# A change to a kernel

A Trainium2 kernel in raw Bass. Each change is traced through the code before it is run; then its result is given, and at the end why.

## The inputs

From the reference program:

~~~python
D_MODEL = 1024
BATCH = 1
SEQ = 256
DEPTH = 1
N_MIXERS = 4
RMS_EPS = 1e-6
N_MOD = 6
SB_HEADS = 16
SB_HEAD_DIM = D_MODEL // SB_HEADS
SB_QBLOCK = 128
GLA_HEADS = 4
GLA_DK = D_MODEL // (2 * GLA_HEADS)
GLA_DV = D_MODEL // GLA_HEADS
GLA_GATE_RANK = 16
GLA_GATE_TAU = 16.0
GLA_CHUNK = 64
GLA_IN = 2 * GLA_HEADS * GLA_DK + 2 * GLA_HEADS * GLA_DV + GLA_GATE_RANK
CONV_WIDTH = 3
DIL_PATTERNS = ((128, 1), (512, 4), (2048, 16))
DIL_GROUPS = len(DIL_PATTERNS)
DIL_HEADS = 8
DIL_HEAD_DIM = 64
DIL_QBLOCK = 128
MOE_GROUPS = 4
MOE_PER_GROUP = 8
MOE_EXPERTS = MOE_GROUPS * MOE_PER_GROUP
MOE_TOPK = 2
MOE_D_FF = D_MODEL // 2
MOE_BLOCK = 128
N_SB = (DEPTH + 3) // N_MIXERS
N_GLA = (DEPTH + 2) // N_MIXERS
N_CONV = (DEPTH + 1) // N_MIXERS
N_DIL = DEPTH // N_MIXERS
DEPTH_2 = 2
HEAD_DIM = 64
Q_BLOCK = 128
NEG_INF = -1e30
A_HEADS = 8
A_LATENT = 256
IDX_HEADS = 8
IDX_DIM = 64
TOPK_MAX = 256
B_HEADS = 4
C_HEADS = 16
REL_BUCKETS = 32
REL_MAX_DIST = 128
PEER_HEADS = 8
def setup_inputs(seed=0):
    out = dict(first_inputs(seed))
    for name, value in second_inputs(seed + 1).items():
        if name != "x":
            out[name + "_2"] = value
    return out
def setup_inputs(seed=0):
    import zlib
    import numpy as np
    out = dict(_drawn_inputs(seed))
    spreads = {}
    factors = {'ada_b': 3.432,
     'norm_g': 3.775,
     'moe_b_grp': 8.0,
     'moe_b_exp': 8.0,
     'norm_mix_2': 5.2,
     'norm_ffn_2': 4.685,
     'norm_final_2': 2.81,
     'a_kv_norm_2': 8.0,
     'b_subln_2': 8.0}
    for name, (base, spread) in spreads.items():
        noise = np.random.default_rng([zlib.crc32(name.encode()), seed]).standard_normal(out[name].shape)
        drawn = base * np.exp(spread * noise) if base else spread * noise
        out[name] = __import__('jax').numpy.asarray(drawn.astype(out[name].dtype))
    for name, factor in factors.items():
        out[name] = (out[name] * factor).astype(out[name].dtype)
    return out
~~~

## The kernel

This version passes the check below. Parts that the changes do not touch are left out, as marked.

~~~python
import math
from contextlib import ExitStack
import concourse.bass as bass
from concourse import mybir
F32 = mybir.dt.float32
BF16 = mybir.dt.bfloat16
U32 = mybir.dt.uint32
I32 = mybir.dt.int32
ALU = mybir.AluOpType
ACT = mybir.ActivationFunctionType
AX_X = mybir.AxisListType.X
P = 128
# ... lines 13 to 24 left out
MAPW = 3 * P
# ... lines 26 to 82 left out
def two_block_kernel(nc, I, out):
    with ExitStack() as ctx:
# ... lines 85 to 88 left out
        ps = ctx.enter_context(nc.psum_tensor("psum", [P, 8, HALF], F32))
# ... lines 90 to 94 left out
        ident = sb("ident", [P, P])
# ... lines 96 to 101 left out
        before = sb("before", [P, P])
        ident_16 = sb("ident_16", [P, P], BF16)
        ahead_add = sb("ahead_add", [P, P], BF16)
        causal_add = sb("causal_add", [P, MAPW])
# ... lines 106 to 265 left out
        NORM = {"mix1": (0, 0, 0), "moe": (1, 0, 3), "even": (2, 1, 0), "peer0": (3, 1, 3), "odd": (4, 2, 0), "peer1": (5, 2, 3)}
# ... lines 267 to 371 left out
        WEIGH_SECOND = (4, 3)
# ... lines 373 to 464 left out
        def _(sp):
# ... lines 466 to 480 left out
            def load_mixer(stage, first, pieces, begun=0):
                n = first
                for i, (j, g) in enumerate(groups_of(stage)):
                    if i >= begun:
                        load_group(j, g)
                    for _ in range(pieces[i]):
# ... lines 487 to 598 left out
            for i, (n, g) in enumerate(groups_of("odd")):
# ... lines 600 to 610 left out
                for _ in range((0, 0, 3, 5, 5, 3, 0, 0, 0)[i]):
# ... lines 612 to 624 left out
        def _(pool):
            step = stepper(pool, pool_step)
            step(pool.memset(ident[:, :], 0.0))
            step(pool.affine_select(out=ident[:, :], in_=ident[:, :], compare_op=ALU.not_equal, fill=1.0,
# ... lines 629 to 634 left out
            step(pool.memset(causal_add[:, :], 0.0))
# ... lines 636 to 639 left out
            step(pool.tensor_copy(ident_16[:, :], ident[:, :]))
# ... lines 641 to 643 left out
            step(pool.affine_select(out=diag_blocks(causal_add[:, :]), in_=diag_blocks(causal_add[:, :]),
# ... lines 645 to 678 left out
        def _(act):
# ... lines 680 to 798 left out
            def take_row(stage, bank):
                act.wait_ge(named("row_made"), ROW_TURN[stage])
                act.activation(row[:, :], ps[:, bank:bank + 2, :].rearrange("p b n -> p (b n)"), ACT.Copy).then_inc(row_loaded, 16)
# ... lines 802 to 831 left out
            def moe_pass(p):
                def take_xe(j, h):
                    act.wait_ge(named("xe_psum"), p * 2 * QUADS + 2 * j + h + 1)
                    bank = 7 if (j, h) == (0, 1) else 4
                    act.activation(xe[j % 2][:, 4 * h:4 * h + 4, :].rearrange("p k s -> p (k s)"), ps[:, bank, :],
# ... lines 837 to 934 left out
            def peer(stage):
# ... lines 936 to 944 left out
                def copy_tok(b):
                    act.wait_ge(named("ht_psum"), 4 * (L + 1) + b + 1)
                    bank = 4 + b if b < 2 else 2 * (groups_here[1][0] % 2) + b - 2
                    act.activation(h_tok[:, b // 2, (b % 2) * HALF:(b % 2 + 1) * HALF], ps[:, bank, :],
# ... lines 949 to 1002 left out
                def gelus(first, count):
                    last = L * T + first + count - 1
# ... lines 1005 to 1007 left out
                    cols = slice(first % BODY, first % BODY + count)
# ... lines 1009 to 1097 left out
        def _(pe):
            def project(n, g, pauses={}):
# ... lines 1100 to 1115 left out
                elif g["kind"] in "TW":
                    cols += IDX_HEADS if g["kind"] == "W" else 0
                    for t in range(NT):
                        for k in range(nk):
                            before_row(k)
                            last = pe.matmul(ps[:, b + t, 0:cols], src[:, k, t * P:(t + 1) * P], w[:, k, 0:cols],
                                             start=(k == 0), stop=(k == nk - 1), skip_group_check=bool(pauses))
# ... lines 1123 to 1126 left out
                        before_row(k)
                        last = pe.matmul(ps[:, b, 0:T], w[:, k, 0:P], src[:, k, :], start=(k == 0), stop=(k == nk - 1))
                else:
                    for k in range(nk):
                        before_row(k)
                        last = pe.matmul(ps[0:cols, b, 0:T], w[:, k, 0:cols], src[:, k, :],
                                         start=(k == 0), stop=(k == nk - 1))
                last.then_inc(proj_done, 1)
            def odd_scores(p):
                pe.wait_ge(named("pair_added"), PAIR_BASE["odd"] + p)
                pe.wait_ge(proj_out, groups_of("odd")[2 if p < PAIRS_OF // 2 else 4][0] + 1)
                for side in range(2):
                    q, k = map_q(2 * p + side)
                    pe.matmul(ps[:, 4 + side, 0:P], q[:, 0:P], k[:, 0:P], start=True, stop=False, skip_group_check=True)
                for side in range(2):
                    q, k = map_q(2 * p + side)
                    last = pe.matmul(ps[:, 4 + side, P:MAPW], q[:, P:T], k[:, 0:T], start=False, stop=True, skip_group_check=True)
                last.then_inc(named("pair_scored"), 1)
            def turn_first(q):
                pe.wait_ge(named("pair_normed"), PAIR_BASE["odd"] + 2 * q + 2)
                for j in range(4):
                    last = pe.transpose(ps[:, TURN_FIRST[q], j * P:(j + 1) * P], forget_maps[:, 4 * q + j, 0:P], ident[:, :])
                last.then_inc(named("pair_turned"), 1)
            def weigh_first(q):
                pe.wait_ge(named("turned_out"), FIRST_AT + q + 1)
                for h in range(4 * q, 4 * q + 4):
                    lo, p = HEAD * (h % 2), h // 2
                    last = pe.matmul(ps[lo:lo + HEAD, WEIGH_FIRST[p // 4], p % 4 * P:(p % 4 + 1) * P], v_tok[:, 0, h * HEAD:(h + 1) * HEAD],
                                     first_pT[:, h, :], start=True, stop=True, skip_group_check=True)
                last.then_inc(named("pair_weighed"), 1)
            def turn_second(p):
                if p >= 2:
                    pe.wait_ge(named("turned_out"), SECOND_AT + p - 1)
                for j in range(4):
                    last = pe.transpose(ps[:, TURN_SECOND[p % 2], j * P:(j + 1) * P],
                                        forget_maps[:, 2 * p + j // 2, (1 + j % 2) * P:(2 + j % 2) * P], ident[:, :])
                last.then_inc(named("pair_turned"), 1)
            def weigh_second(p):
                pe.wait_ge(named("turned_out"), SECOND_AT + p + 1)
                bank, at = WEIGH_SECOND[p // 4], p % 4 * P
                for c in range(2):
                    for side in range(2):
                        lo, h = HEAD * side, 2 * p + side
                        last = pe.matmul(ps[lo:lo + HEAD, bank, at:at + P], v_tok[:, c, h * HEAD:(h + 1) * HEAD],
                                         second_pT[p % 2][:, side, c * P:(c + 1) * P], start=(c == 0), stop=(c == 1), skip_group_check=True)
                last.then_inc(named("pair_weighed"), 1)
            def transpose_tile(stage, t):
                pe.wait_ge(xn_low, 2 * ROOTED[stage] + t + 1)
                pe.wait_ge(xn_high, 2 * ROOTED[stage] + t + 1)
                for half in range(2):
                    bank = turned_bank(stage, t, half)
                    for k in range(4):
                        last = pe.transpose(ps[:, bank, k * P:(k + 1) * P], xn[:, t, (4 * half + k) * P:(4 * half + k + 1) * P],
                                            ident[:, :])
                    last.then_inc(xt_done, 1)
            def out_products(n, g, t, ks, first=0, final=KC - 1):
                for k in ks:
                    last = pe.matmul(ps[:, out_bank(n, t), :], oT[:, k, t * P:(t + 1) * P], wring[n % 3][:, k, :],
                                     start=(k == first), stop=(k == final), skip_group_check=True)
                return last
            def project_out(stage):
                (na, ga), (nb, gb) = groups_of(OUT_OF[stage])[-2:]
                pe.wait_ge(w_loaded[na % 3], w_turns(na))
                pe.wait_ge(proj_out, na - 1)
                out_products(na, ga, 0, range(KC)).then_inc(named("out_begun"), 1)
                pe.wait_ge(w_loaded[nb % 3], w_turns(nb))
                pe.wait_ge(proj_out, nb - 1)
                out_products(nb, gb, 0, range(KC)).then_inc(named("out_begun"), 1)
                project_second(stage)
            def project_second(stage):
                na, ga = groups_of(OUT_OF[stage])[-2]
                out_products(na, ga, 1, range(5))
                transpose_tile(stage, 0)
                out_products(na, ga, 1, range(5, KC)).then_inc(proj_done, 1)
            def project_first(stage, ks):
                order = PAIR_ORDER[stage]
                for k in ks:
                    for n, g in groups_of(stage)[-2:]:
                        if k == order[0]:
                            pe.wait_ge(w_loaded[n % 3], w_turns(n))
# ... lines 1207 to 1212 stand in the diff
                    t, half = b // 2, b % 2
                    pe.wait_ge(xn_done[t], n // 2 + 1)
                    for k in range(4):
                        last = pe.transpose(ps[:, b, k * P:(k + 1) * P], xn[:, t, (4 * half + k) * P:(4 * half + k + 1) * P],
                                            ident[:, :])
                    last.then_inc(xt_done, 1)
            high_rows = []
            def hT_made(stage):
                pe.wait_ge(hT_low, 2 * (NORM[stage][0] + 1))
                high_rows.append(2 * (NORM[stage][0] + 1))
            def before_row(k):
                if k == KC // 2 and high_rows:
                    pe.wait_ge(hT_high, high_rows.pop())
            def spread_piece(n):
                pe.wait_ge(ada_loaded[n % len(ada_ring["mix1"])], 16 * ada_turns(n))
                for g in range(4):
                    last = pe.matmul(ps[32 * g:32 * (g + 1), 7, :], c_silu[:, n:n + 1].broadcast_to([P, 32]),
                                     ada_ring["mix1"][n % len(ada_ring["mix1"])][:, g * HALF:(g + 1) * HALF],
                                     start=(n == 0), stop=(n == KC - 1), skip_group_check=True)
                last.then_inc(ada_direct, 1)
                if n == KC - 1:
                    pe.wait_ge(ada_direct, KC)
                    pe.sem_inc(ada_rows, 1)
            def sum_third(n):
                stage, _ = ada_stage(n * KC)
                pe.wait_ge(ada_used, KC * n)
                pe.wait_ge(mod_made, n)
                for g in range(4):
                    last = pe.matmul(ps[32 * g:32 * (g + 1), 7, :], ones[:, 0:32], ada_acc[stage][n % 2][:, g * HALF:(g + 1) * HALF],
                                     start=True, stop=True, skip_group_check=True)
                last.then_inc(ada_rows, 1)
            def turn_row(n):
                pe.wait_ge(ada_row_out, n + 1)
                for j in range(4):
                    last = pe.transpose(ps[:, 7, j * P:(j + 1) * P], ada_row[:, j * P:(j + 1) * P], ident[:, :])
                last.then_inc(ada_sums, 1)
            def make_row(stage, bank):
                _, a, v = NORM[stage]
                v += 2
                pe.wait_ge(mod_made, 3 * a + v // 2 + 1)
                for k in range(KC):
                    last = pe.matmul(ps[:, bank + k // 4, k % 4 * P:(k % 4 + 1) * P], mod_cols[:, a, v, k:k + 1].broadcast_to([P, P]),
                                     ident[:, :], start=True, stop=True)
                last.then_inc(named("row_made"), 1)
            pe.wait_ge(ident_made, 1)
            pe.wait_ge(named("c_loaded"), 16 * 2)
            pe.transpose(ps[:, 6, 0:2 * KC], vec_raw[0:2 * KC, 0, :], ident[0:2 * KC, 0:2 * KC]).then_inc(named("vec_turned"), 1)
            pe.wait_ge(vec_loaded, 16 * 9)
            pe.transpose(ps[:, 5, 0:112], vec_raw[0:112, 0, :], ident[0:112, 0:112])
            pe.transpose(ps[:, 5, P:P + 96], vec_raw[0:96, 1, :], ident[0:96, 0:96]).then_inc(named("vec_turned"), 1)
            pe.wait_ge(consts_made, 1)
            transpose_norm("mix1")
            pe.wait_ge(c_ready, 1)
            for n in range(KC):
                spread_piece(n)
            turn_row(0)
            hT_made("mix1")
            for i, (n, g) in enumerate(groups_of("mix1")[:-2]):
                project(n, g)
                if i in (2, 4):
                    sum_third(i // 2)
                if i in (3, 5):
                    turn_row(i // 2)
            pe.wait_ge(proj_out, 6)
            def stick_scores(p):
                if p >= Z_RING:
                    pe.wait_ge(named("stick_exp"), p - Z_RING + 1)
                r = 2 * (p % Z_RING)
                for side in range(2):
                    q, k = map_q(2 * p + side)
                    pe.matmul(ps[:, r + side, 0:T], k[:, 0:P], q, start=True, stop=False, skip_group_check=True)
                for side in range(2):
                    q, k = map_q(2 * p + side)
                    pe.matmul(ps[:, r + side, T:MAPW], k[:, P:T], q[:, P:T], start=False, stop=False, skip_group_check=True)
                for side in range(2):
                    last = pe.matmul(diag_blocks(ps[:, r + side, 0:MAPW]), ident_16[:, :],
                                     ahead_add[:, :].unsqueeze(1).broadcast_to([P, 2, P]),
                                     start=False, stop=False, skip_group_check=True)
                last.then_inc(score_done, 1)
            def stick_sums(p):
# ... lines 1293 to 1295 left out
                for side in range(2):
                    z = ps[:, r + side, :]
                    pe.matmul(z[:, 0:T], neg_tri[:, :], keep[:, side, 0:T], start=False, stop=False, skip_group_check=True)
                    pe.matmul(z[:, T:MAPW], neg_tri[:, :], keep[:, side, T:MAPW], start=False, stop=False, skip_group_check=True)
                for side in range(2):
                    last = pe.matmul(ps[:, r + side, P:T], neg_ones[:, :], keep[:, side, T:MAPW], start=False, stop=True,
                                     skip_group_check=True)
                last.then_inc(named("stick_sum"), 1)
            def stick_values(p):
# ... lines 1305 to 1311 left out
                for side in range(2):
                    lo = HEAD * side
                    pe.matmul(o[lo:lo + HEAD, :], v_tok[:, 0, (2 * p + side) * HEAD:(2 * p + side + 1) * HEAD],
                              a[:, side, 0:T], start=True, stop=False, skip_group_check=True)
                for side in range(2):
                    lo = HEAD * side
                    last = pe.matmul(o[lo:lo + HEAD, P:T], v_tok[:, 1, (2 * p + side) * HEAD:(2 * p + side + 1) * HEAD],
                                     a[:, side, T:MAPW], start=False, stop=True, skip_group_check=True)
# ... lines 1320 to 1335 left out
            def moe_pass(p):
                def dispatch(j, h):
                    bank = 7 if (j, h) == (0, 1) else 4
# ... lines 1339 to 1342 left out
                    for k in range(4):
                        for t in range(NT):
                            last = pe.matmul(ps[:, bank, k * P:(k + 1) * P], h_tok[:, t, (4 * h + k) * P:(4 * h + k + 1) * P],
                                             disp[:, t, :], start=(t == 0), stop=(t == NT - 1))
                    last.then_inc(named("xe_psum"), 1)
                def gate_up(e):
# ... lines 1349 to 1353 left out
                    for k in range(KC):
                        if k == KC // 2 and e in HALVED:
                            pe.wait_ge(named(f"gu_rest{e}"), p * 16 + 16)
                        for q in range(QUAD):
                            last = pe.matmul(ps[SLOTS * q:SLOTS * (q + 1), 6 + e % 2, 0:2 * FQ],
                                             xe[e // QUAD % 2][:, k, SLOTS * (e % QUAD):SLOTS * (e % QUAD + 1)],
                                             moe_gu[e % EXPERT_BUFS][:, k, q, :],
                                             start=(k == 0), stop=(k == KC - 1), skip_group_check=True)
# ... lines 1362 to 1364 left out
                def turn(e):
                    b = e % 2
                    pe.wait_ge(named("act_done"), p * EXPERTS + e + 1)
                    pe.transpose(ps[:, 6 + b, 2 * FQ:2 * FQ + P], act_e[b][:, :], ident[:, :]).then_inc(named("act_turned"), 1)
                    pe.wait_ge(named("comb_made"), p * EXPERTS + e + 1)
                    for t in range(NT):
                        last = pe.transpose(ps[:, 5, (2 * b + t) * P:(2 * b + t + 1) * P], comb[b][:, t, :], ident[:, :])
                    last.then_inc(named("comb_turned"), 1)
                def down(e):
# ... lines 1374 to 1376 left out
                    for f in range(FF // P):
                        for q in range(QUAD):
                            last = pe.matmul(ps[SLOTS * q:SLOTS * (q + 1), 6 + b, 0:DQ], turned_act[b][:, SLOTS * f:SLOTS * (f + 1)],
                                             moe_dn[e % EXPERT_BUFS][:, f, q * DQ:(q + 1) * DQ],
                                             start=(f == 0), stop=(f == FF // P - 1), skip_group_check=True)
                    last.then_inc(named("y_done"), 1)
                def combine(e, first):
# ... lines 1384 to 1386 left out
                    for t in range(NT):
                        for q in range(QUAD):
                            rows = slice(SLOTS * q, SLOTS * (q + 1))
                            last = pe.matmul(ps[:, q, t * DQ:(t + 1) * DQ], turned_comb[b][rows, t, :], y_e[b][rows, :],
                                             start=(first and t == 0), stop=True, skip_group_check=True)
# ... lines 1392 to 1406 left out
            def turn_tokens(b):
                for k in range(4):
                    last = pe.transpose(ps[:, b, k * P:(k + 1) * P], hT[:, 4 * (b % 2) + k, (b // 2) * P:(b // 2 + 1) * P],
                                        ident[:, :])
# ... lines 1411 to 1421 left out
            for t in range(NT):
                last = pe.transpose(ps[:, 4, t * 64:t * 64 + ROUTES], logits_T[0:ROUTES, t * P:(t + 1) * P], ident[0:ROUTES, 0:ROUTES])
# ... lines 1424 to 1430 left out
            pe.matmul(ps[:, 5, 64:64 + EXPERTS], before[:, :], chosen[:, 1, :], start=False, stop=True)
            pe.matmul(ps[:, 5, 128:128 + EXPERTS], ones[:, :], chosen[:, 0, :], start=True, stop=False)
            pe.matmul(ps[:, 5, 128:128 + EXPERTS], ones[:, :], chosen[:, 1, :], start=False, stop=True
                      ).then_inc(named("route_pe"), 1)
            pe.wait_ge(named("h_tok_ready"), 4)
            pe.wait_ge(row_loaded, 16 * ROW_TURN["moe"])
            moe_pass(0)
            overflow(pe, moe_pass)
            def softmax_attention(stage):
                base, order = PAIR_BASE[stage], PAIR_ORDER[stage]
                def scores(i):
                    n, p = base + i, order[i]
                    if n:
                        pe.wait_ge(named("pair_added"), n)
                    for side in range(2):
                        q, k = map_q(2 * p + side)
                        pe.matmul(ps[:, 4 + side, 0:P], q[:, 0:P], k[:, 0:P], start=True, stop=False, skip_group_check=True)
                    for side in range(2):
                        q, k = map_q(2 * p + side)
                        last = pe.matmul(ps[:, 4 + side, P:MAPW], q[:, P:T], k[:, 0:T], start=False, stop=True, skip_group_check=True)
                    last.then_inc(named("pair_scored"), 1)
                def turn(i):
                    n, p = base + i, order[i]
                    pe.wait_ge(named("pair_normed"), n + 1)
                    if n:
                        pe.wait_ge(named("turned_out"), n)
                    for bank, side in ((0, 1),) if is_diff(stage, p) else ((0, 0), (1, 1)):
                        for c in range(3):
                            last = pe.transpose(ps[:, bank, c * P:(c + 1) * P], sm[n % SM_BUFS][:, side, c * P:(c + 1) * P], ident[:, :])
                    last.then_inc(named("pair_turned"), 1)
                def weigh(i):
                    n, p = base + i, order[i]
                    pe.wait_ge(named("turned_out"), n + 1)
                    pT = sm_pT[n % 2]
                    if is_diff(stage, p):
                        hb = p - DSA_HEADS // 2
                        v = v_tok[:, :, DSA_HEADS * HEAD + 2 * HEAD * hb:DSA_HEADS * HEAD + 2 * HEAD * (hb + 1)]
                        o = ps[:, 2 + hb // 2, (hb % 2) * T:(hb % 2 + 1) * T]
                        pe.matmul(o, v[:, 0, :], pT[:, 0, 0:T], start=True, stop=False, skip_group_check=True)
                        pe.matmul(o[:, P:T], v[:, 1, :], pT[:, 0, T:MAPW], start=False, stop=True,
                                  skip_group_check=True).then_inc(named("pair_weighed"), 1)
                        return
                    if p:
                        pe.wait_ge(named("pair_out"), (DSA_HEADS // 2 if stage == "odd" else 0) + p)
                    for side in range(2):
                        lo = HEAD * side
                        pe.matmul(ps[lo:lo + HEAD, 6, 0:T], v_tok[:, 0, (2 * p + side) * HEAD:(2 * p + side + 1) * HEAD],
                                  pT[:, side, 0:T], start=True, stop=False, skip_group_check=True)
                    for side in range(2):
                        lo = HEAD * side
                        last = pe.matmul(ps[lo:lo + HEAD, 6, P:T], v_tok[:, 1, (2 * p + side) * HEAD:(2 * p + side + 1) * HEAD],
                                         pT[:, side, T:MAPW], start=False, stop=True, skip_group_check=True)
                    last.then_inc(named("pair_weighed"), 1)
                for i in range(PAIRS_OF + 3):
                    if i < PAIRS_OF:
                        scores(i)
                    if 2 <= i < PAIRS_OF + 2:
                        turn(i - 2)
                    if stage == "even" and i == 3:
                        pe.wait_ge(row_loaded, 16 * ROW_TURN["even"])
                    if stage == "even" and i == PAIRS_OF - 1:
                        pe.wait_ge(named("diff_act"), 1)
                        for h in range(DIFF_HEADS):
                            last = pe.matmul(ps[32 * h:32 * (h + 1), 7, 0:T], ones[:, 0:32], diff_sq[:, h, :], start=True, stop=True,
                                             skip_group_check=True)
                        last.then_inc(named("diff_pe"), 1)
                    if stage == "even" and i == PAIRS_OF:
                        pe.wait_ge(named("diff_act"), 3)
                        for h in range(DIFF_HEADS):
                            last = pe.matmul(ps[:, 2 + h // 2, h % 2 * T:(h % 2 + 1) * T], ident[:, 32 * h:32 * h + 1].broadcast_to([P, P]),
                                             diff_std, start=True, stop=True, skip_group_check=True)
                        last.then_inc(named("diff_pe"), 1)
                    if stage == "even" and i == PAIRS_OF + 1:
                        pe.wait_ge(named("diff_dve"), 1)
                        project_first("even", (4,))
                    if stage == "even" and i == PAIRS_OF + 2:
                        project_first("even", (0,))
                    if i >= 3:
                        weigh(i - 3)
                    if stage == "even" and i == PAIRS_OF + 1:
# ... lines 1511 to 1516 stand in the diff
            project(*even[0])
            project(*even[1])
            project(*even[2])
            pe.wait_ge(named("latent_dve"), KV_SCALED)
            for c in range(LATENT // P):
                for t in range(NT):
                    last = pe.transpose(ps[:, 6, c * T + t * P:c * T + (t + 1) * P], ckv_tok[:, t, c * P:(c + 1) * P], ident[:, :])
            last.then_inc(named("kv_turned"), 1)
            def idx_scores(h):
                if h >= 2:
                    pe.wait_ge(named("idx_relu_done"), h - 1)
                lo = HEAD * (h % 2)
                q, k = qidx[lo:lo + HEAD, h // 2, :], kidx[lo:lo + HEAD, :]
                z = ps[:, 4 + h % 2, :]
                pe.matmul(z[:, 0:P], q[:, 0:P], k[:, 0:P], start=True, stop=False, skip_group_check=True)
                pe.matmul(z[:, P:MAPW], q[:, P:T], k[:, 0:T], start=False, stop=True, skip_group_check=True).then_inc(score_done, 1)
            pe.wait_ge(proj_out, even[2][0] + 1)
            for i in range(4):
                idx_scores(2 * i)
                idx_scores(2 * i + 1)
                project(*even[3 + i])
                if i in (0, 2):
                    sum_third(4 + i // 2)
                if i in (1, 3):
                    turn_row(4 + i // 2)
            pe.wait_ge(named("latent_dve"), CKV_TURNED)
            project(*even[7])
            sum_third(6)
            project(*even[8])
            pe.wait_ge(proj_out, even[8][0])
            make_row("even", 2)
            turn_row(6)
            pe.wait_ge(proj_out, even[8][0] + 1)
            pe.wait_ge(named("idx_relu_done"), IDX_HEADS)
            softmax_attention("even")
            pe.wait_ge(named("pair_out"), DSA_HEADS // 2)
            project_first("even", (3,))
            project_second("peer0")
            def peer(stage):
                L = layer_of(stage)
                split = stage == "peer1"
                groups_here = groups_of(stage)
                rows = 2 * NORM[stage][0]
                if split:
                    transpose_tile(stage, 0)
                    turn_second(5)
                    weigh_second(4)
                    pe.wait_ge(named("pair_out"), PAIRS_OF // 2 + 3)
                pe.wait_ge(named("keys_loaded"), 16 * (L + 1))
                for a in range(2):
                    last = pe.transpose(ps[:, 4, a * P:(a + 1) * P], keys_raw[:, a, :], ident[:, :])
                last.then_inc(named("keys_psum"), 1)
                def turn_tok(b):
                    bank = 4 + b if b < 2 else 2 * (groups_here[1][0] % 2) + b - 2
                    for k in range(4):
                        last = pe.transpose(ps[:, bank, k * P:(k + 1) * P], hT[:, 4 * (b % 2) + k, (b // 2) * P:(b // 2 + 1) * P],
                                            ident[:, :])
                    last.then_inc(named("ht_psum"), 1)
                def key_scores(i, t, part=range(GQ)):
                    if part == range(2):
                        pe.wait_ge(named("head_out"), 2 * L + 1)
                        pe.wait_ge(named("keysT_ready"), L + 1)
                    elif part == range(2, GQ):
                        pe.wait_ge(named("head_out"), 2 * L + 2)
                        pe.wait_ge(named("keys_copied"), keys_at(L, 0, 0) - 1)
                    elif (i, t) == (1, 1):
                        pe.wait_ge(named("late_out"), L + 1)
                    elif split and (i, t) == (1, 0):
                        pe.wait_ge(named("head_out"), 2 * L + 3)
                    else:
                        pe.wait_ge(proj_out, groups_here[i][0] + 1)
                    if keys_ahead(L, i, t):
                        pe.wait_ge(named("keys_copied"), keys_at(L, *keys_ahead(L, i, t)))
                    for j in part:
                        q = GQ * i + j
                        last = pe.matmul(ps[:, 6 + t, j * P:(j + 1) * P], qkT[:, q, t * P:(t + 1) * P],
                                         keysT[:, q % 2, :], start=True, stop=True)
                    last.then_inc(named("key_scored"), 1)
                def project_step(i, at):
                    n, g = groups_here[i]
                    b = 2 * (n % 2)
                    if at == 0:
                        pe.wait_ge(w_loaded[n % 3], w_turns(n))
                        pe.wait_ge(proj_out, n - 1)
                    f, k = at // KC, at % KC
                    last = pe.matmul(ps[:, b + f // 2, (f % 2) * T:(f % 2 + 1) * T], wring[n % 3][:, k, f * P:(f + 1) * P],
                                     hT[:, k, :], start=(k == 0), stop=(k == KC - 1), skip_group_check=True)
                    if at == 4 * KC - 1:
                        last.then_inc(proj_done, 1)
                def tile_products(i, t, f, ks):
                    n, _ = groups_here[i]
                    at = f % 2 * T + t * P
                    for k in ks:
                        last = pe.matmul(ps[:, 2 * (n % 2) + f // 2, at:at + P], wring[n % 3][:, k, f * P:(f + 1) * P],
                                         hT[:, k, t * P:(t + 1) * P], start=(k == 0), stop=(k == KC - 1), skip_group_check=True)
                    return last
                head, second = groups_here[0][0], groups_here[1][0]
                last_out = groups_of(OUT_OF[stage])[-1]
                pe.wait_ge(w_loaded[head % 3], w_turns(head))
                pe.wait_ge(hT_low, rows + 1)
                tile_products(0, 0, 0, range(KC // 2))
                pe.wait_ge(hT_high, rows + 1)
                tile_products(0, 0, 0, range(KC // 2, KC))
                tile_products(0, 0, 1, range(KC)).then_inc(named("head_projected"), 1)
                if split:
                    turn_second(6)
                    weigh_second(5)
                    turn_second(7)
                    key_scores(0, 0, range(2))
                    weigh_second(6)
                    weigh_second(7)
                    first_out = groups_of(OUT_OF[stage])[-2]
                    out_products(*first_out, 1, range(KC // 2))
                    pe.wait_ge(named("pair_out"), PAIRS_OF // 2 + 4)
                    out_products(*first_out, 1, range(KC // 2, KC)).then_inc(proj_done, 1)
                    tile_products(0, 0, 2, range(KC))
                    tile_products(0, 0, 3, range(KC)).then_inc(named("head_projected"), 1)
                    turn_tok(0)
                    turn_tok(1)
                    key_scores(0, 0, range(2, GQ))
                    out_products(*last_out, 1, range(KC)).then_inc(proj_done, 1)
                    pe.wait_ge(w_loaded[second % 3], w_turns(second))
# ... lines 1639 to 1644 stand in the diff
                    out_products(*last_out, 1, range(2, KC)).then_inc(proj_done, 1)
                    pe.wait_ge(proj_out, head - 1)
                    tile_products(0, 0, 2, range(KC))
                    tile_products(0, 0, 3, range(KC)).then_inc(named("head_projected"), 1)
                    pe.wait_ge(w_loaded[second % 3], w_turns(second))
                    tile_products(1, 0, 0, range(KC // 2))
                    key_scores(0, 0, range(2, GQ))
                    tile_products(1, 0, 0, range(KC // 2, KC))
                    tile_products(1, 0, 1, range(KC))
                    transpose_tile(stage, 1)
                    turn_tok(0)
                    turn_tok(1)
                    pe.wait_ge(hT_low, rows + 2)
                    pe.wait_ge(hT_high, rows + 2)
                    for f in range(4):
                        last = tile_products(0, 1, f, range(KC))
                    last.then_inc(proj_done, 1)
                    tile_products(1, 0, 2, range(KC // 2))
                    key_scores(0, 1)
                    tile_products(1, 0, 2, range(KC // 2, KC))
                    tile_products(1, 0, 3, range(KC)).then_inc(proj_done, 1)
                    key_scores(1, 0)
                def weigh(m):
                    t, k = m // P, m % P
                    s = m % RING
                    pe.wait_ge(named("diag_made"), batches_at(L, m))
                    pe.wait_ge(named(f"uv_loaded{s}"), 16 * ((L * T + m) // RING + 1))
                    for half in range(2):
                        last = pe.matmul(ps[:, 4 + 2 * t + half, :], diag[:, s, :], uv_rows[s][:, D + half * HALF:D + (half + 1) * HALF],
                                         start=(k == 0), stop=(k == P - 1), skip_group_check=True)
                        if m == T - 1 and half == 0:
                            last.then_inc(named("y_low_done"), 1)
                    last.then_inc(named("v_used"), 1)
                for m in range(T):
                    if split and m == SECOND_AT_PICK:
                        key_scores(1, 0)
                        transpose_tile(stage, 1)
                    if split and FIRST_AT_PICK <= m < FIRST_AT_PICK + KC:
                        f, k = divmod((m - FIRST_AT_PICK) * 4, KC)
                        if m == FIRST_AT_PICK:
                            pe.wait_ge(proj_out, head)
                            pe.wait_ge(hT_low, rows + 2)
                            pe.wait_ge(hT_high, rows + 2)
                        last = tile_products(0, 1, f, range(k, k + 4))
                        if m == FIRST_AT_PICK + KC - 1:
                            last.then_inc(proj_done, 2)
                    if split and m == FIRST_KEYS_AT:
                        key_scores(0, 1)
                    if split and QUICK_AT <= m < QUICK_AT + 2 * KC:
                        project_step(2, 2 * (m - QUICK_AT))
                        project_step(2, 2 * (m - QUICK_AT) + 1)
                    for i in (3,) if split else (2, 3):
                        if PROJECT_AT[i] <= m < PROJECT_AT[i] + 4 * KC:
                            project_step(i, m - PROJECT_AT[i])
                    for i in (2, 3):
                        if KEYS_AT[i] <= m < KEYS_AT[i] + NT:
                            key_scores(i, m - KEYS_AT[i])
                    if LATE_AT <= m < LATE_AT + 4 * KC:
                        f, k = (m - LATE_AT) // KC, (m - LATE_AT) % KC
                        if m == LATE_AT:
                            pe.wait_ge(proj_out, groups_here[3][0] + 1)
                        last = tile_products(1, 1, f, (k,))
                        if m == LATE_AT + 4 * KC - 1:
                            last.then_inc(named("late_projected"), 1)
                    if m == LATE_KEYS_AT:
                        key_scores(1, 1)
                    if m == LATE_TOKENS_AT:
                        turn_tok(2)
                        turn_tok(3)
                    if m == ROW_AT:
                        pe.wait_ge(named("keys_copied"), KEY_PARTS * (L + 1))
                        make_row(stage, 6)
                    if m == P:
                        pe.wait_ge(row_loaded, 16 * ROW_TURN[stage])
# ... lines 1719 to 1725 stand in the diff
                project(n, g, ({}, {}, {}, {16: 0, 32: 1}, {16: 2, 32: 3}, {4: 4, 10: 5, 16: 6}, {6: 7})[i])
                if i == 4:
                    sum_third(7)
                if i == 5:
                    turn_row(7)
            sum_third(8)
            pe.wait_ge(proj_out, odd[5][0] + 1)
            make_row("odd", 0)
            pe.wait_ge(named("pair_added"), PAIR_BASE["odd"] + PAIRS_OF)
            turn_first(0)
            turn_first(1)
            turn_row(8)
            turn_first(2)
            pe.wait_ge(proj_out, odd[6][0] + 1)
            turn_first(3)
            weigh_first(0)
            weigh_first(1)
            weigh_first(2)
            weigh_first(3)
            pe.wait_ge(row_loaded, 16 * ROW_TURN["odd"])
            turn_second(0)
            turn_second(1)
            pe.wait_ge(mod_made, 9)
            pe.wait_ge(named("pair_out"), PAIRS_OF // 2 + 1)
            project_first("odd", range(PAIRS_OF // 2))
            pe.wait_ge(named("pair_out"), PAIRS_OF // 2 + 2)
            project_first("odd", range(PAIRS_OF // 2, PAIRS_OF))
            weigh_second(0)
            turn_second(2)
            weigh_second(1)
            turn_second(3)
            weigh_second(2)
            turn_second(4)
            weigh_second(3)
            peer("peer1")
        @block.vector
        def _(dve):
            step = stepper(dve, dve_step)
            def rms(stage):
                n = x_updates(stage)
                dve.wait_ge(ssq_done, n + 1)
                dve.tensor_scalar(var[:, :], ssq[:, 0, :], 1.0 / D, EPS, ALU.mult, ALU.add).then_inc(var_done, 1)
                dve.wait_ge(std_done, n + 1)
                dve.reciprocal(rstd[:, :], std[:, :]).then_inc(named("rstd_done"), 1)
                dve.wait_ge(named("rstd_done"), n + 1)
            def fold_gain(stage):
                n, a, v = NORM[stage]
                dve.scalar_tensor_tensor(a_cols[:, :], mod_cols[:, a, v + 1, :], 1.0, vec_cols[:, 0, KC * (2 + n):KC * (3 + n)],
                                         ALU.add, ALU.mult).then_inc(named("a_cols_made"), 1)
                dve.wait_ge(named("a_cols_made"), n + 1)
            def low_rows(stage, t):
                n, a, v = NORM[stage]
                dve.wait_ge(xt_done, 4 * n + 2 * t + 1)
                for k in range(4):
                    last = dve.tensor_scalar(hT[:, k, t * P:(t + 1) * P], ps[:, turned_bank(stage, t, 0), k * P:(k + 1) * P],
                                             a_cols[:, k:k + 1], mod_cols[:, a, v, k:k + 1], ALU.mult, ALU.add)
                last.then_inc(hT_low, 1)
            def norm(stage):
                n, a, v = NORM[stage]
                if n:
                    fold_gain(stage)
                rms(stage)
                dve.tensor_scalar(xn[:, 0, :], x[:, 0, :], rstd[:, 0:1], None, ALU.mult).then_inc(xn_done[0], 1)
                if not n:
                    copy_row(0)
                    dve.wait_ge(named("vec_ready"), 1)
                    take_third(0)
                    fold_gain(stage)
                for t in range(NT):
                    low_rows(stage, t)
            def residual_part(stage, half, t):
                n, g = groups_of(OUT_OF[stage])[half - 2]
                cols = slice(half * HALF, (half + 1) * HALF)
                if t == 0:
                    dve.wait_ge(named("out_begun"), 2 * TILED[stage] + half + 1)
                else:
                    dve.wait_ge(proj_done, n + 1)
                scaled = dve.tensor_tensor(xn[:, t, cols], ps[:, out_bank(n, t), :], row[:, cols], ALU.mult)
                if t == NT - 1:
                    scaled.then_inc(proj_out, 1)
# ... lines 1806 to 2166 left out
            def peer(stage):
# ... lines 2168 to 2175 left out
                def find_picks(u, first_head, count):
                    t, i = u // 4, u % 4
                    half = count < GH
                    dve.wait_ge(named("keys_copied"), keys_at(L, i, t) - (1 if half and first_head == 0 else 0))
                    at = t * HP + GQ * i + 2 * first_head
                    nq, nk = 2 * count, count * PEER_K
                    rows = [(at + j, key_score[:, at + j, :], key_left[:, j, :]) for j in range(nq)]
                    for r, s, _ in rows:
# ... lines 2184 to 2193 left out
                    for r, _, left in rows:
# ... lines 2195 to 2198 left out
                    for r, _, left in rows:
# ... lines 2200 to 2203 left out
                    square = [P, count, PEER_K, PEER_K]
# ... lines 2205 to 2208 left out
                    mark(dve.tensor_tensor(cand[:, 0:count, :].rearrange("p h (a b) -> p h a b", b=PEER_K),
# ... lines 2210 to 2216 left out
                    heads = [(top + h, first_head + h, cand[:, h, :], cand_left[:, h, :]) for h in range(count)]
                    for r, _, s, _ in heads:
# ... lines 2219 to 2228 left out
                    for r, _, _, left in heads:
# ... lines 2230 to 2233 left out
                    for r, at_h, _, left in heads:
# ... lines 2235 to 2238 left out
                    flat = best_at[:, first_head:first_head + count, :].rearrange("p h k -> p (h k)")
# ... lines 2240 to 2248 left out
                    for hits, place, _, _ in sides:
# ... lines 2250 to 2254 left out
                    for hits, _, own, _ in sides:
                        as_heads = hits.rearrange("p (h k) m -> p h k m", h=count)
# ... lines 2257 to 2260 left out
                    for hits, _, _, pick in sides:
# ... lines 2262 to 2270 left out
                def gates(u):
# ... lines 2272 to 2275 left out
                    for _ in range(4):
# ... lines 2277 to 2290 left out
                def weights(first, count):
                    used = L * T + first + count - RING
                    dve.wait_ge(named("gelu_done"), batches_at(L, first + count - 1))
                    if used > 0:
                        dve.wait_ge(named("v_used"), used)
                    for m in range(first, first + count):
                        g = gate.rearrange("p h k -> p (h k)")[:, m:m + 1]
                        last = dve.scalar_tensor_tensor(diag[:, m % RING, :], ident[:, :], gelu[:, m % BODY:m % BODY + 1],
                                                        g.broadcast_to([P, P]), ALU.mult, ALU.mult)
                    last.then_inc(named("diag_made"), 1)
                for _ in find_picks(0, 0, 1):
# ... lines 2302 to 2306 left out
                for _ in find_picks(0, 1, 1):
                    pass
                for _ in gates(0):
# ... lines 2310 to 2361 left out
            def odd_scored(p):
# ... lines 2363 to 2366 left out
                step(dve.tensor_tensor(maps, causal_add[:, :].unsqueeze(1).broadcast_to([P, 2, MAPW]), maps, ALU.subtract))
# ... lines 2368 to 2440 left out
~~~

## The check

Each version is built for the chip and then run in the instruction-level simulator with its race detector on. The run must end, and the outputs must be finite and agree with the reference within bounds. A version can fail by a data race, a semaphore race, a deadlock, NaN or inf, wrong values, a read of memory that it has not written, or a refusal by the build. The simulator fills memory that was never written with NaN and refuses most reads of bytes that still belong to an earlier tile.

## Change 1, to the kernel above

~~~diff
--- before.py
+++ after.py
@@ -1207,6 +1207,9 @@
                         last = out_products(n, g, 0, (k,), order[0], order[-1])
                         if k == order[-1]:
                             last.then_inc(named("out_begun"), 1)
+            def keep_busy(bank, count):
+                for _ in range(count):
+                    pe.matmul(ps[:, bank, 0:MAPW], ident[:, :], causal_add[:, :], start=True, stop=True, skip_group_check=True)
             def transpose_norm(stage):
                 n = NORM[stage][0]
                 for b in range(4):
@@ -1511,6 +1514,7 @@
                         project_first("even", (5, 6))
                     if stage == "even" and i == PAIRS_OF + 2:
                         project_first("even", (7, 1, 2))
+            keep_busy(7, 13)
             transpose_norm("even")
             hT_made("even")
             even = groups_of("even")
@@ -1639,6 +1643,7 @@
                     for f in range(4):
                         last = tile_products(1, 0, f, range(KC))
                     last.then_inc(named("head_projected"), 1)
+                    keep_busy(6, 3)
                 else:
                     out_products(*last_out, 1, range(2))
                     key_scores(0, 0, range(2))
@@ -1719,7 +1724,9 @@
                     weigh(m)
             peer("peer0")
             transpose_tile("odd", 0)
+            keep_busy(4, 4)
             transpose_tile("odd", 1)
+            keep_busy(4, 1)
             hT_made("odd")
             odd = groups_of("odd")
             for i, (n, g) in enumerate(odd[:-2]):
~~~

### Trace

1. The diff by hunk.
 - Hunk 1 defines `keep_busy(bank, count)`: `count` matmuls of `ident` by `causal_add` into `ps[:, bank, 0:MAPW]`, columns 0 to 383, with no wait and no increment.
 - Hunk 2 adds `keep_busy(7, 13)` before `transpose_norm("even")`.
 - Hunk 3 adds `keep_busy(6, 3)` in the `split` branch of `peer`, after the second group's first-tile products.
 - Hunk 4 adds `keep_busy(4, 4)` and `keep_busy(4, 1)` around `transpose_tile("odd", 1)`.

2. Are the operands legal? `ident` is [128,128] and `causal_add` is [128,384], both with F32 as the apparent default. The output is 384 fp32 = 1536 bytes, inside one 2 KiB bank. Both operands are written by Pool, and the PE queue has `pe.wait_ge(consts_made, 1)` near its start. The increment of `consts_made` stands in left-out lines. `weigh_first` and others use the same kind of operand and output, so legality closes on shape, dtype and memory.

3. Hunk 2, bank 7. Its users in the preceding pass are gate_up, turn and down with `6 + e % 2` or `6 + b`, and dispatch for (0,1). The last expert, e = 31, has b = 1, so `down(31)` fills bank 7 columns 0:DQ. `combine` multiplies by `y_e[b]`, which is the evacuated form of that bank; its wait is left out, but the read of `y_e` must follow the evacuation in order to be correct. PE then adds garbage in bank 7 after that read. Later writers there (`sum_third`, the `diff_sq` matmul) use `start=True`. No printed line shows another reader at this moment, so nothing printed condemns this hunk.

4. Hunk 4, bank 4. `weigh(m)` uses `4 + 2 * t + half`: tile 0 owns banks 4 and 5, tile 1 owns 6 and 7. `transpose_tile("odd", 0)` first waits on `xn_low` and `xn_high` for tile 0, and that tile's normalised rows depend on the evacuated y of banks 4 and 5. So the old contents of bank 4 are gone by then. Could bank 4 hold the fresh transposes? `turned_bank` is left out, so this stays open and carries no weight.

5. Hunk 3, bank 6. The only `peer` with `split = stage == "peer1"` is the last stage. PE issues, in order: `key_scores(0, 0, range(2))`, the two `weigh_second` calls, `out_products(*first_out, ...)`, tile products 2 and 3, `turn_tok(0)`, `turn_tok(1)`, `key_scores(0, 0, range(2, GQ))`, `out_products(*last_out, 1, range(KC)).then_inc(proj_done, 1)`, `pe.wait_ge(w_loaded[second % 3], w_turns(second))`, four `tile_products(1, 0, f, range(KC))`, then the three new matmuls.

6. What lies in bank 6 then? `key_scores` writes `ps[:, 6 + t, j * P:(j + 1) * P]`; with t = 0, j = 0, 1 fill columns 0:256, and j = 2, 3 fill 256:512. The second half waits on `keys_copied` at `keys_at(L, 0, 0) - 1`, which covers only the first half's evacuation. Its own `key_scored` increment hands columns 256:512 to another engine, whose copy raises `keys_copied` to `keys_at(L, 0, 0)`, the value `find_picks(0, 1, 1)` awaits.

7. Does any wait between that increment and the new matmuls cover the copy? `out_products` and `tile_products` hold none. The one wait is `w_loaded[second % 3]`. With head = n and second = n + 1, the ring slot was last used by group n - 2, which is `first_out`; its `proj_done` is raised before `key_scores(0, 0, range(2, GQ))`. A load that waits for that says nothing about `keys_copied`. The ordinary next writer of a scores bank does wait: `if keys_ahead(L, i, t): pe.wait_ge(named("keys_copied"), ...)`. `keep_busy` lacks that line.

8. So the new matmuls write columns 0:384 of bank 6, overlapping 256:384 of scores that another engine may still be reading, with nothing ordering the two. The many products in between only make the delay likely, not ordered. The Trainium skill's PSUM page also has PE writes and another engine's accesses to one bank × quadrant needing a semaphore, by bank rather than by address. Could the copy be on PE itself? PE cannot read PSUM, so the reader is necessarily another queue.

9. Ranking. Step 8 is unordered on every schedule, whether or not the copy happens to finish early; if it came late, one head's scores would turn into mask values. No new wait or increment is added, so a deadlock or semaphore race has no source. The forecast is a data race on bank 6 in the last `peer` stage, between the second batch of key scores being copied out and `keep_busy(6, 3)`.

Verdict before the run: it fails with a data race (chance of passing: 5 in 100).

### Result

The version failed with a data race.

~~~text
PsumBankConflict: PSUM bank conflict (core 0): PE WRITE(psum) and the earlier Activation READ(psum) both use PSUM bank 6, partitions 0-31, and nothing orders them: the earlier instruction is Activation instruction #514 and engine PE is only synchronized with Activation instructions through #513.
Prior Instruction I-4189 : ACT Activation wait:S[key_scored]>=11 out=[dt.float32@sb_area_set+26480:[[47104, 128], [1, 256]]] in=[dt.float32@psum_set+3328:[[4096, 128], [1, 256]], 0, 1, 0] func=ActivationFunctionType.Copy  update:S[keys_copied]++1
Current Instruction I-12351 :  PE Matmult out=[dt.float32@psum_set+3072:[[4096, 128], [1, 384]]] in=[dt.float32@sb_causal_add_set:[[384, 128], [1, 384]], dt.float32@sb_ident_set:[[128, 128], [1, 128]]] start_tensor_calc=True stop_tensor_calc=True tile_size=(128, 128) tile_position=(0, 0) 
~~~

## Trying a fix

Steps 6 to 8 found it: I-12351 is a matmul of `keep_busy(6, 3)`, and Activation #514, I-4189, is the copy of bank 6 columns 256 to 511 after `key_scored` reaches 11. PE is ordered only through #513, so the repair tried here supplies the wait for that copy.

~~~diff
--- before.py
+++ after.py
@@ -1644,4 +1644,5 @@
                         last = tile_products(1, 0, f, range(KC))
                     last.then_inc(named("head_projected"), 1)
+                    pe.wait_ge(named("keys_copied"), keys_at(L, 0, 0))
                     keep_busy(6, 3)
                 else:
~~~

The count is the one that `find_picks(0, 1, 1)` awaits, so it covers copy #514. PE has already issued the scores and the `head_projected` increment, so the copy should not depend on anything after the new wait. A deadlock would need a left-out Activation wait for later PE work. Wrong values from the calls on banks 7 and 4 remain a smaller risk, since the run passed those calls without a reported race. Chance of passing: 90 in 100.

The patched version passed the check.

The pass confirms that one wait on the copy's count orders the three matmuls, with no deadlock; the patched version was not run on a chip. The patch cures the fault and keeps every matmul of the change. It gives up the freedom of PE to start `keep_busy(6, 3)` before that copy ends. That the copy needs no later PE work rested on left-out Activation lines, as the forecast allowed. The printed lines show no other place to mend.

## Why change 1 failed

The rule is in the Trainium skill's PSUM page: TensorE writes and ScalarE accesses to one bank and quadrant must be ordered. Before the change, PE's next printed write to bank 6 here was `key_scores(1, 0)`, which has the `keys_ahead` guard. That page has the chip raise `PSUM_COLLISION` when they coincide, and late timing would also overwrite scores, so a run on the chip could end with that error or with wrong values; this was not run.

The trace in hindsight. The forecast was right, and steps 6 to 8 decided it. Step 7's claim about when the ring slot is reloaded is reasoning over left-out loader lines; the message bears out its result, that nothing orders PE after the copy. Step 3 rested on the left-out waits of `combine`, and step 4 on the left-out `turned_bank`. The patched version keeps `keep_busy(7, 13)` and both calls on bank 4 and passes, which settles both doubts for the simulator.

To carry over. When filler matmuls are added to a PSUM bank, find the reads and writes that other engines make in the same bank and quadrants, before and after. Check that waits, direct or through a chain, order each of them against the fillers, and that no data which the fillers overwrite is still needed.
